# A change to a kernel

A Trainium2 kernel in raw Bass. Each change is traced through the code before it is run; then its result is given, and at the end why.

## The inputs

From the reference program:

~~~python
D_MODEL = 1024
BATCH = 1
SEQ = 128
DEPTH = 2
DEC_BATCH = 1
DEC_SEQ = 512
PAST_LEN = 128
GRID_W = 64
N_MIXERS = 2
N_ATTN_LAYERS = (DEPTH + 1) // 2
N_POOL_LAYERS = DEPTH // 2
HEAD_DIM = 128
N_HEADS = D_MODEL // HEAD_DIM
N_KV_HEADS = N_HEADS // 4
QKV_DIM = (N_HEADS + 2 * N_KV_HEADS) * HEAD_DIM
ROPE_THETA = 10000.0
Q_BLOCK = 128
POOL_WINDOWS = (2, 4, 8, 16)
N_POOL_GROUPS = len(POOL_WINDOWS)
POOL_GROUP_DIM = D_MODEL // N_POOL_GROUPS
N_EXPERTS = 16
CAPACITY_FACTOR = 2
D_FF_EXPERT = D_MODEL
N_MOD = 6
EPS = 1e-6
kernel_name = "hybrid_dit_attn_pool_ecmoe_step"
_drawn_inputs = setup_inputs
def setup_inputs(seed: int = 0) -> dict:
    key = jax.random.key(seed)
    ks = jax.random.split(key, 20)
    f32 = jnp.float32
    nrm = lambda k, shape, s: jax.random.normal(k, shape, f32) * s
    return {
        "x_prompt": nrm(ks[0], (BATCH, SEQ, D_MODEL), 1.0),
        "x_sample": nrm(ks[1], (DEC_BATCH, DEC_SEQ, D_MODEL), 1.0),
        "cache_k": nrm(ks[2], (DEC_BATCH, N_ATTN_LAYERS, PAST_LEN, N_KV_HEADS, HEAD_DIM), 1.0),
        "cache_v": nrm(ks[3], (DEC_BATCH, N_ATTN_LAYERS, PAST_LEN, N_KV_HEADS, HEAD_DIM), 1.0),
        "c": nrm(ks[4], (DEC_BATCH, D_MODEL), 1.0),
        "c_ctx": nrm(ks[5], (D_MODEL,), 1.0),
        "norm1": 1.0 + nrm(ks[6], (DEPTH, D_MODEL), 0.01),
        "norm2": 1.0 + nrm(ks[7], (DEPTH, D_MODEL), 0.01),
        "w_ada": nrm(ks[8], (DEPTH, D_MODEL, N_MOD * D_MODEL), D_MODEL ** -0.5),
        "b_ada": nrm(ks[9], (DEPTH, N_MOD * D_MODEL), 0.01),
        "w_qkv": nrm(ks[10], (N_ATTN_LAYERS, D_MODEL, QKV_DIM), D_MODEL ** -0.5),
        "q_norm": 1.0 + nrm(ks[11], (N_ATTN_LAYERS, HEAD_DIM), 0.01),
        "k_norm": 1.0 + nrm(ks[12], (N_ATTN_LAYERS, HEAD_DIM), 0.01),
        "w_o": nrm(ks[13], (N_ATTN_LAYERS, N_HEADS * HEAD_DIM, D_MODEL), (N_HEADS * HEAD_DIM) ** -0.5),
        "w_pool": nrm(ks[14], (N_POOL_LAYERS, N_POOL_GROUPS, POOL_GROUP_DIM, POOL_GROUP_DIM), POOL_GROUP_DIM ** -0.5),
        "pool_scale": 1.0 + nrm(ks[15], (N_POOL_LAYERS, D_MODEL), 0.1),
        "w_router": nrm(ks[16], (DEPTH, D_MODEL, N_EXPERTS), D_MODEL ** -0.5),
        "w_e_gate": nrm(ks[17], (DEPTH, N_EXPERTS, D_MODEL, D_FF_EXPERT), D_MODEL ** -0.5),
        "w_e_up": nrm(ks[18], (DEPTH, N_EXPERTS, D_MODEL, D_FF_EXPERT), D_MODEL ** -0.5),
        "w_e_down": nrm(ks[19], (DEPTH, N_EXPERTS, D_FF_EXPERT, D_MODEL), D_FF_EXPERT ** -0.5),
    }
def setup_inputs(seed=0):
    import zlib
    import numpy as np
    out = dict(_drawn_inputs(seed))
    spreads = {}
    factors = {'norm1': 4.55, 'q_norm': 6.544, 'k_norm': 6.173, 'norm2': 7.172}
    for name, (base, spread) in spreads.items():
        noise = np.random.default_rng([zlib.crc32(name.encode()), seed]).standard_normal(out[name].shape)
        drawn = base * np.exp(spread * noise) if base else spread * noise
        out[name] = __import__('jax').numpy.asarray(drawn.astype(out[name].dtype))
    for name, factor in factors.items():
        out[name] = (out[name] * factor).astype(out[name].dtype)
    return out
~~~

## The kernel

This version passes the check below. Parts that the changes do not touch are left out, as marked.

~~~python
from contextlib import ExitStack
import numpy as np
import concourse.bass as bass
from concourse import mybir
F32 = mybir.dt.float32
F32R = mybir.dt.float32r
ALU = mybir.AluOpType
ACT = mybir.ActivationFunctionType
AX = mybir.AxisListType
P = 128
D = 1024
KD = D // P
LAT, CTX = 512, 128
T = LAT + CTX
TT = T // P
LT = LAT // P
# ... lines 17 to 23 left out
CAP_L, CAP_C = 2 * LAT // NE, 2 * CTX // NE
# ... lines 25 to 27 left out
NMOD = 6
MC = NMOD * KD
# ... lines 30 to 34 left out
ZW = Z_C + CTX + PADZ
UC = 512
KH = KD // 2
FRING = 12
RRING, SRING = 4, 4
ROWS = (CAP, P)
SH1, SC1, G1, SH2, SC2, G2 = (KD * m for m in range(NMOD))
V_C, V_CTX, V_N1, V_N2, V_PS, V_Q, V_K, V_ROWS = 0, 8, 16, 32, 48, 56, 57, 58
T_ID, T_SWAP, T_IOTA, T_INV, T_COS, T_SIN, T_COLS = 0, 128, 256, 320, 832, 1344, 1856
# ... lines 44 to 59 left out
    sign = np.where(p % (2 * n) < n, f(-1), f(1))[:, None]
    tab[:, T_COS:T_COS + LAT] = np.cos(ang)
    tab[:, T_SIN:T_SIN + LAT] = np.sin(ang) * sign
    return tab
# ... lines 64 to 83 stand in the diff
            self.at[prefix + name] = (b, o[b], opens[b], f[b], fills[b], unit, UNITS // SRING)
            o[b] += 1
            f[b] += u is None
# ... lines 87 to 93 stand in the diff
GATHER_USES = [("XE0", 0, None), ("XE1", 1, None), ("XEc", 2, None)]
SPLITS = UNITS * NP
POOL_UNIT = SPLITS
def pair_uses(gather):
    uses = []
    for e in range(2):
        n = UNITS // 2 * e
        uses += [(f"G{e}0", 0, n + 1), (f"U{e}0", 1, n + 3)]
        if e == 0:
            uses += [("PT", 6, None), ("PTc", 7, None)]
        uses += [(f"G{e}1", 2, n + 5), (f"T{e}0", 4, None), (f"U{e}1", 3, n + 7)]
        uses += [(f"D{e}0", 5, n + 10), (f"T{e}1", 7, None), (f"D{e}1", 6, n + 11)]
    uses += GATHER_USES if gather else []
    uses += [(f"C{d}", b, None) for d, b in enumerate((4, 7, 3, 0, 1, 2, 4, 7))]
    return uses + [("Cc0", 5, None), ("Cc1", 6, None)]
def plan_psum(unit_of, base):
    u = PsumUses()
    def last_of(kind, n):
        return "front", unit_of[(kind, n)] + 1
    u.take("vec", 7)
    u.take("bada", 6)
    for n in range(2 * TT):
        u.take(f"x{n}", n % 6)
    def norm(i):
# ... lines 118 to 125 stand in the diff
            last = {5: ("qkv", 0), 9: ("qkv", 1)}.get(n)
            u.take(f"hc{n}", 2 * (n % 2) + 1, last_of(*last) if last else None)
        if n == 1:
            for m, b in enumerate((6, 0, 6)):
                u.take(f"v{m}", b, last_of("qkv", 2) if m == 2 else None)
        if 1 <= n <= len(HEADS):
            u.take(f"hsl{n - 1}", 4)
# ... lines 133 to 140 stand in the diff
        if n < NH * TT:
            u.take(f"S{n}", 2 * (n % 2))
        if 2 <= n < NH * TT + 2:
            u.take(f"T{n - 2}", 4)
        if n >= 3 and (n - 3) % TT >= TT - 2:
            u.take(f"O{n - 3}", 6)
    for d in range(KD):
        u.take(f"wol{d}", 2 * (d % 2))
        u.take(f"woc{d}", 2 * (d % 2) + 1, last_of("wo", d // 4) if d % 4 == 3 else None)
    for lay in range(2):
        if lay == 1:
            norm(2)
            for d in range(KD):
                u.take(f"pl{d}", 2 * (d % 2))
                u.take(f"pc{d}", 2 * (d % 2) + 1, ("raw", POOL_UNIT) if d == KD - 1 else None)
        norm(2 * lay + 1)
        u.take(f"rt{lay}", 2)
        for n in range(2 * TT):
            u.take(f"ht{lay}_{n}", 3 + n % 3)
# ... lines 160 to 162 left out
        for name, b, _ in GATHER_USES:
# ... lines 164 to 170 left out
def build(nc, a, out):
    front = weight_order()
    unit_of = {u: 2 * n for n, u in enumerate(front)}
    base = {0: 0, 1: POOL_UNIT + 1}
    use = plan_psum(unit_of, base)
    with ExitStack() as ctx:
        def sb(name, *shape):
            return ctx.enter_context(nc.sbuf_tensor(name, [P, *shape], F32))
        def sem(name):
            return ctx.enter_context(nc.semaphore(name))
        xT = sb("xT", KD, T)
        bufH = sb("bufH", KD * ZW)
        tab = sb("tab", T_COS)
        vec_rows = sb("vec_rows", P)
        bada_rows = sb("bada_rows", P)
        vec = sb("vec", V_ROWS)
        bada = sb("bada", 2 * MC)
        cond = sb("cond", KD, 2)
        mod = [sb(f"mod{i}", MC, 2) for i in range(2)]
        amp = [sb(f"amp{i}", KD, 2) for i in range(4)]
        gate_pool = sb("gate_pool", KD, 2)
        wr = sb("wr", 2, KD, NE)
        ones = sb("ones", P)
# ... lines 194 to 199 stand in the diff
        top8 = sb("top8", 8)
        free = [-(-nc.sbuf_base // 64) * 64]
        def place(name, at, *shape, dtype=F32):
            return nc.alloc_sbuf_tensor_at(name, [P, *shape], dtype, offset=at), at + 4 * int(np.prod(shape))
        slots_at = free[0]
        unit_bytes = 4 * KH * UC
        fring = [place(f"front{n}", slots_at + unit_bytes * n, KH, UC)[0] for n in range(FRING)]
        raw_w = [place(f"raw_w{n}", slots_at + unit_bytes * n, KH, UC)[0] for n in range(RRING)]
        split_w = [place(f"split_w{n}", slots_at + unit_bytes * (RRING + 2 * n), 2, KH, UC, dtype=F32R)[0]
                   for n in range(SRING)]
        shared_at = slots_at + unit_bytes * FRING
        bufQ, at = place("bufQ", shared_at, KD * T)
        bufS, at = place("bufS", at, 8704)
        xe, at = place("xe", shared_at, 2, 2 * KD * P + P, dtype=F32R)
        hT, at = place("hT", at, 2, KD, P, dtype=F32R)
        ye, at = place("ye", at, 2, D, dtype=F32R)
        ye_c, at = place("ye_c", at, 2, D, dtype=F32R)
        put, at = place("put", at, LAT, dtype=F32R)
        put_c, at = place("put_c", at, CTX, dtype=F32R)
        hid, at = place("hid", at, 2, UC)
        pick, at = place("pick", at, LT, 2, CAP_L)
        pick_c, at = place("pick_c", at, 2, CAP_C)
        pick_w, at = place("pick_w", at, 2, CAP_L)
        gates, at = place("gates", at, 4)
        ident, swap = tab[:, T_ID:T_ID + P], tab[:, T_SWAP:T_SWAP + P]
# ... lines 225 to 255 left out
        work = view(bufS, 6016, T)
        mask = view(bufS, 6656, T)
        cum = view(bufS, 7296, T)
        zeros = view(bufS, 7936, T)
# ... lines 260 to 266 stand in the diff
        def xe_ctx(part):
            full_rows = xe[:, part, :]
            return [full_rows[:, CAP_L:CAP_L + KD * P].rearrange("p (k c) -> p k c", c=P)[:, :, 0:CAP_C],
# ... lines 270 to 282 left out
        front_full = [sem(f"front_full{n}") for n in range(FRING)]
        front_used = [sem(f"front_used{n}") for n in range(FRING)]
        raw_full = [sem(f"raw_full{n}") for n in range(RRING)]
        raw_used = [sem(f"raw_used{n}") for n in range(RRING)]
        split_used = [sem(f"split_used{n}") for n in range(SRING)]
        rounded = sem("rounded")
        xeh_ready = sem("xeh_ready")
# ... lines 290 to 297 stand in the diff
        amp_ready = sem("amp_ready")
        nsq_ready = sem("nsq_ready")
        nsq_used = sem("nsq_used")
# ... lines 301 to 316 left out
        def full(name, i=0):
            _, _, _, n, per, unit, per_unit = use[name]
            if unit is None:
                return bank_full[use[name][0]], n + 1 + (per * i if per else 0)
            kind, u = unit
            sems = {"front": front_used, "raw": raw_used, "split": split_used}[kind]
            return sems[u % len(sems)], u // len(sems) + 1 + (per_unit * i if per_unit else 0)
# ... lines 324 to 326 left out
        def fills(name):
            return full(name)[0], 1
        def empties(name):
            return bank_empty[use[name][0]], 1
        def taken(name, i=0):
            s, v = empty(name, i)
            return s, v + 1
        def wait_empty(eng, name, i=0):
            s, v = empty(name, i)
            if not isinstance(v, int) or v > 0:
                eng.wait_ge(s, v)
# ... lines 338 to 345 left out
        def _(sp):
# ... lines 347 to 349 left out
            for n, (kind, m) in enumerate(front):
                for r in range(2):
                    u = 2 * n + r
                    if u >= FRING:
                        sp.wait_ge(front_used[u % FRING], u // FRING)
                    sp.dma_start(fring[u % FRING][:, :, :],
                                 unit_cols[kind](m)[P * KH * r:P * KH * (r + 1), :]
                                 .rearrange("(k p) n -> p k n", p=P)).then_inc(front_full[u % FRING], 16)
            def expert_units(lay, e0, first, i=0):
                for e in range(2):
                    for m, (w, c, r) in enumerate(EXPERT_UNITS):
                        u = base[lay] + UNITS // 2 * e + m + first
                        src = {"g": a["w_e_gate"], "u": a["w_e_up"], "d": a["w_e_down"]}[w]
                        if isinstance(i, int) and u < RRING:
                            last = (2 * len(front) - 1 - u) // FRING * FRING + u
                            sp.wait_ge(front_used[u], last // FRING + 1)
# ... lines 366 to 380 left out
            for t in range(TT):
                sp.wait_ge(*taken(f"y{2 * t}"))
                sp.wait_ge(*taken(f"y{2 * t + 1}"))
# ... lines 384 to 387 left out
        def _(pool):
            pool.wait_ge(*taken("v2"))
            pool.dma_start(out["new_v"][0, 0].rearrange("t h d -> t (h d)"),
                           V[:, TT, :]).then_inc(new_v_stored, 16)
            pool.wait_ge(*taken("newk"))
# ... lines 393 to 406 left out
        @block.tensor
        def _(pe):
            def front_unit(kind, n):
# ... lines 410 to 415 stand in the diff
            pe.wait_ge(ident_loaded, 16)
            pe.wait_ge(vec_loaded, 16 * 7)
            pe.transpose(bank("vec", 0, V_ROWS), vec_rows[0:V_ROWS, :],
                         ident[0:V_ROWS, 0:V_ROWS]).then_inc(*fills("vec"))
            pe.wait_ge(bada_loaded, 16)
            pe.transpose(bank("bada", 0, 2 * MC), bada_rows[0:2 * MC, :],
                         ident[0:2 * MC, 0:2 * MC]).then_inc(*fills("bada"))
            for t in range(TT):
                pe.wait_ge(x_loaded[t], 16)
                for half in range(2):
                    name = f"x{2 * t + half}"
                    wait_empty(pe, name)
                    for k in range(4):
                        kk = 4 * half + k
                        mm = pe.transpose(bank(name, P * k, P * (k + 1)),
                                          x_rows[:, t, P * kk:P * (kk + 1)], ident)
                    mm.then_inc(*fills(name))
            def norm_stats(i):
                wait_empty(pe, f"ssl{i}")
                wait_empty(pe, f"ssc{i}")
                for k in range(KD):
# ... lines 437 to 440 left out
                                   start=(k == 0), stop=(k == KD - 1))
                    if k == KD - 1:
                        ml.then_inc(*fills(f"ssl{i}"))
# ... lines 444 to 469 stand in the diff
                c = h if kind == "k" else h % 4
                w = front_unit("qkv", m)
                wait_empty(pe, f"hl{n}")
                wait_empty(pe, f"hc{n}")
                for k in range(KD):
# ... lines 475 to 480 left out
                    if kind == "q" and c == 3 and k == KH - 1:
                        mc.then_inc(*first_half_used("qkv", m))
                ml.then_inc(*fills(f"hl{n}"))
                mc.then_inc(*fills(f"hc{n}"))
            def values():
                w = front_unit("qkv", 2)
                for t in range(TT):
# ... lines 488 to 491 left out
                    for k in range(KD):
                        mm = pe.matmul(bank(name, o, o + NKV * HD), hA[:, k, P * t:P * (t + 1)],
                                       w(k)[:, NKV * HD:2 * NKV * HD], start=(k == 0), stop=(k == KD - 1))
                        if t == TT - 1 and k == KH - 1:
                            mm.then_inc(*first_half_used("qkv", 2))
                    if t % 2 == 1 or t == TT - 1:
                        mm.then_inc(*fills(name))
            def head_stats(n):
# ... lines 500 to 502 left out
                pe.matmul(bank(f"hsl{n}", 0, LAT), ones[:, :], sqh[:, n % 2, 0:LAT],
                          start=True, stop=True).then_inc(*fills(f"hsl{n}"))
                pe.matmul(bank(f"hsc{n}", 0, CTX), ones[:, :], sqh[:, n % 2, LAT:T],
                          start=True, stop=True).then_inc(*fills(f"hsc{n}"))
            def rotate(n):
# ... lines 508 to 511 left out
                pe.matmul(bank(f"rot{n}", 0, LAT), swap, raw[:, n % 2, 0:LAT],
                          start=True, stop=True).then_inc(*fills(f"rot{n}"))
            for n in range(len(HEADS) + 2):
                if n < len(HEADS):
                    project(n)
                if n == 1:
                    values()
                if 1 <= n <= len(HEADS):
# ... lines 520 to 527 stand in the diff
                mm = pe.transpose(bank("cachek", P * g, P * (g + 1)),
                                  cache_rows[:, HD * g:HD * (g + 1)], ident)
            mm.then_inc(*fills("cachek"))
            wait_empty(pe, "newk")
            pe.wait_ge(head_ready, NKV)
            for g in range(NKV):
                mm = pe.transpose(bank("newk", P * g, P * (g + 1)), kTc[:, g, :], ident)
            mm.then_inc(*fills("newk"))
            def scores(n):
# ... lines 537 to 542 left out
                if t < LT:
                    if n == 0:
                        pe.wait_ge(*taken("cachek"))
                        pe.wait_ge(*taken("v2"))
# ... lines 547 to 550 left out
                mm.then_inc(*fills(f"S{n}"))
            def probs_turn(n):
                wait_empty(pe, f"T{n}")
                pe.wait_ge(probs_ready, n + 1)
                for c in range(TT if n % TT < LT else 1):
                    mm = pe.transpose(bank(f"T{n}", P * c, P * (c + 1)),
                                      probs[:, n % 3, P * c:P * (c + 1)], ident)
                mm.then_inc(*fills(f"T{n}"))
            def weigh(n):
# ... lines 560 to 562 left out
                pe.wait_ge(*taken(f"T{n}"))
# ... lines 564 to 567 left out
                else:
                    mm = pe.matmul(bank(f"O{n}", 0, CTX), V[:, TT, HD * g:HD * (g + 1)], pTc[:, :],
                                   start=True, stop=True)
                mm.then_inc(*fills(f"O{n}"))
# ... lines 572 to 583 stand in the diff
                c = d % 4
                wait_empty(pe, f"wol{d}")
                wait_empty(pe, f"woc{d}")
                for h in range(NH):
# ... lines 588 to 591 left out
                    if c == 3 and h == KH - 1:
                        mc.then_inc(*first_half_used("wo", d // 4))
                ml.then_inc(*fills(f"wol{d}"))
                mc.then_inc(*fills(f"woc{d}"))
            def pool_products():
# ... lines 597 to 599 left out
                for k in range(KD):
# ... lines 601 to 610 left out
                    ml.then_inc(*fills(f"pl{k}"))
                    mc.then_inc(*fills(f"pc{k}"))
            def route(lay):
# ... lines 614 to 622 left out
                mm.then_inc(*fills(f"rt{lay}"))
                def turn_h(n):
# ... lines 625 to 630 left out
                    mm.then_inc(*fills(name))
# ... lines 632 to 638 left out
                mm.then_inc(*fills(f"afl{lay}"))
                pe.transpose(bank(f"afc{lay}", 0, P, NE), aff[:, LT, :], ident).then_inc(*fills(f"afc{lay}"))
# ... lines 641 to 647 left out
                mm.then_inc(*fills(f"sl{lay}"))
                pe.wait_ge(*taken(f"ht{lay}_{2 * TT - 1}"))
            def gather(L, n_pick, i=0):
                pe.wait_ge(pick_ready, n_pick)
                for half in range(2):
# ... lines 653 to 661 left out
                    mm.then_inc(*fills(name))
# ... lines 663 to 667 left out
                mm.then_inc(*fills(L + "XEc"))
            def expert_pair(lay, L, pair, i, last):
# ... lines 670 to 677 left out
                def three_passes(name, e, m, high, low, half, closes):
# ... lines 679 to 685 left out
                    if closes:
                        mm.then_inc(*fills(name))
                    else:
                        mm.then_inc(split_used[(first_s + m) % SRING], 1)
                def turn_hidden(e, half):
                    name = L + f"T{e}{half}"
                    wait_empty(pe, name, i)
                    pe.wait_ge(*taken(L + f"U{e}{half}", i))
# ... lines 694 to 696 left out
                    mm.then_inc(*fills(name))
                for e in range(2):
# ... lines 699 to 710 left out
                    if e == 0:
# ... lines 712 to 716 left out
                        mm.then_inc(*fills(L + "PT"))
# ... lines 718 to 723 left out
                        pe.matmul(bank(L + "PTc", CTX + 2, CTX + 4), wide, aff[:, LT, es],
                                  start=True, stop=True).then_inc(*fills(L + "PTc"))
# ... lines 726 to 728 left out
                    for c in range(2):
                        wait_empty(pe, L + f"D{e}{c}", i)
                        if c == 0:
                            pe.wait_ge(*taken(L + f"T{e}0", i))
# ... lines 733 to 737 left out
                    pe.wait_ge(*taken(L + f"T{e}1", i))
                    for c in range(2):
                        three_passes(L + f"D{e}{c}", e, n0 + 10 + c, hidden(0), hidden(1), 1, True)
                pe.wait_ge(*taken(L + "PTc", i))
                for d in range(KD):
                    name = L + f"C{d}"
                    wait_empty(pe, name, i)
                    if d % 4 == 0:
                        pe.wait_ge(*taken(L + f"D1{d // 4}", i))
                    pe.matmul(bank(name, 0, LAT), ye[:, 0, P * d:P * (d + 1)], put[:, :], start=True, stop=False)
                    pe.matmul(bank(name, 0, LAT), ye[:, 1, P * d:P * (d + 1)], put[:, :],
                              start=False, stop=True).then_inc(*fills(name))
                for half in range(2):
# ... lines 751 to 758 left out
                    mm.then_inc(*fills(name))
# ... lines 760 to 767 left out
            pe.wait_ge(*taken("L1zCc1"))
            for n in range(2 * TT):
# ... lines 770 to 775 left out
                mm.then_inc(*fills(name))
        @block.scalar
        def _(act):
            act.dma_start(ident, a["tables"][:, T_ID:T_ID + P]).then_inc(ident_loaded, 16)
            rows = [(V_C, V_CTX, a["c"].rearrange("a (k p) -> (a k) p", p=P)),
# ... lines 781 to 785 left out
            for lo, hi, src in rows:
                act.dma_start(vec_rows[lo:hi, :], src).then_inc(vec_loaded, 16)
# ... lines 788 to 797 left out
            act.wait_ge(*taken("vec"))
            nc.scalar.activation(cond[:, :, :].rearrange("p k t -> p t k"),
                                 vec[:, V_C:V_N1].rearrange("p (t k) -> p t k", t=2),
                                 ACT.Silu).then_inc(cond_ready, 1)
            for n in range(1, 2 * TT, 2):
                act.wait_ge(*full(f"x{n}"))
                nc.scalar.copy(xT[:, 4:8, P * (n // 2):P * (n // 2 + 1)],
                               bank(f"x{n}", 0, 512).rearrange("p (k t) -> p k t", k=4)
                               ).then_inc(*empties(f"x{n}"))
            def norm(i, dst):
                lay, second = i // 2, i % 2
                for k in range(KD):
                    if k >= 2:
                        act.wait_ge(nsq_used, (KD - 1) * i + k - 1)
                    if i == 0 and k == 0:
                        act.wait_ge(*taken("x8"))
                        act.wait_ge(*taken("x9"))
                    if i == 1:
                        act.wait_ge(*taken(f"woc{k}"))
                    if i == 2 and k == 0:
                        act.wait_ge(*taken("L0zCc1"))
                    if i == 3:
                        act.wait_ge(*taken(f"pc{k}"))
                    nc.scalar.activation(sq[:, k % 2, :], xT[:, k, :], ACT.Square).then_inc(nsq_ready, 1)
                act.wait_ge(*full(f"ssl{i}"))
                if i == 0:
                    act.wait_ge(consts_set, 2)
                nc.scalar.activation(rstd[:, 0:LAT], bank(f"ssl{i}", 0, LAT), ACT.Sqrt,
                                     bias=eps[:, :], scale=1.0 / D).then_inc(*empties(f"ssl{i}"))
# ... lines 827 to 832 stand in the diff
                    lat, ctx_ = dst(k)
# ... lines 834 to 840 stand in the diff
                        name = f"v{m}"
                        act.wait_ge(*full(name))
                        if m < 2:
                            nc.scalar.copy(V[:, 2 * m:2 * m + 2, :],
                                           bank(name, 0, 512).rearrange("p (t c) -> p t c", t=2)
                                           ).then_inc(*empties(name))
                        else:
                            nc.scalar.copy(V[:, TT, :], bank(name, 0, NKV * HD)).then_inc(*empties(name))
                if 1 <= n <= len(HEADS):
                    m = n - 1
                    act.wait_ge(*full(f"hsl{m}"))
                    nc.scalar.activation(rrh[:, m % 2, 0:LAT], bank(f"hsl{m}", 0, LAT), ACT.Sqrt,
                                         bias=eps[:, :], scale=1.0 / HD).then_inc(*empties(f"hsl{m}"))
                    act.wait_ge(*full(f"hsc{m}"))
                    nc.scalar.activation(rrh[:, m % 2, LAT:T], bank(f"hsc{m}", 0, CTX), ACT.Sqrt,
                                         bias=eps[:, :], scale=1.0 / HD).then_inc(*empties(f"hsc{m}"))
# ... lines 857 to 862 stand in the diff
                nc.scalar.activation(probs[:, n % 3, 0:w], bank(f"S{n}", 0, w), ACT.Exp,
                                     bias=stat[:, 4 + n % 4:5 + n % 4], scale=HD ** -0.5,
                                     accum_out=stat[:, 8 + n % 4:9 + n % 4]).then_inc(*empties(f"S{n}"))
            def keep_turned(n):
                act.wait_ge(*full(f"T{n}"))
                t = n % TT
                if t < LT:
                    nc.scalar.copy(pT[:, :, P * t:P * (t + 1)],
                                   bank(f"T{n}", 0, KEYS).rearrange("p (c q) -> p c q", q=P)
                                   ).then_inc(*empties(f"T{n}"))
                else:
                    nc.scalar.copy(pTc[:, :], bank(f"T{n}", 0, CTX)).then_inc(*empties(f"T{n}"))
            for n in range(NH * TT + 2):
                if n < NH * TT:
# ... lines 877 to 882 stand in the diff
                if looped or s >= SRING:
                    act.wait_ge(split_used[s % SRING], s // SRING + (UNITS // SRING * i if looped else 0))
                nc.scalar.copy(split_w[s % SRING][:, 0, :, :], raw_w[r % RRING][:, :, :]).then_inc(rounded, 1)
            def keep_tokens(L, i=0):
                act.wait_ge(*full(L + "XEc", i))
                for e, dst in enumerate(xe_ctx(0)):
                    ins = nc.scalar.copy(dst, bank(L + "XEc", 0, KD * SEL_C)
                                         .rearrange("p (k e s) -> p k e s", e=2, k=KD)[:, :, e, :])
                ins.then_inc(xeh_ready, 1)
                for half in (1, 0):
                    nc.scalar.copy(xe_lat(0, half), bank(L + f"XE{half}", 0, 512)
                                   .rearrange("p (k e s) -> p e k s", e=2, k=4)).then_inc(xeh_ready, 1)
            def after_unit(lay, L, pair, m, i, last):
                e, j = m // (UNITS // 2), m % (UNITS // 2)
                if j in (1, 5):
                    name = L + f"G{e}{j // 5}"
                    act.wait_ge(*full(name, i))
                    nc.scalar.activation(hid[0:ROWS[e], j // 5, :], bank(name, 0, UC, ROWS[e]),
                                         ACT.Silu).then_inc(*empties(name))
                if m == 3:
                    act.wait_ge(*full(L + "PT", i))
                    nc.scalar.copy(put[:, :], bank(L + "PT", 0, LAT)).then_inc(*empties(L + "PT"))
                    act.wait_ge(*full(L + "PTc", i))
                    nc.scalar.copy(gates[:, :], bank(L + "PTc", CTX, CTX + 4))
                    nc.scalar.copy(put_c[:, :], bank(L + "PTc", 0, CTX)).then_inc(*empties(L + "PTc"))
                if j in (5, 8):
                    half = int(j == 8)
                    name = L + f"T{e}{half}"
                    act.wait_ge(*full(name, i))
# ... lines 912 to 915 left out
                if j in (10, 11):
                    c = j - 10
                    name = L + f"D{e}{c}"
                    act.wait_ge(*full(name, i))
                    if j == 10 and e == 0:
                        act.wait_ge(*taken(L + "PTc", i))
# ... lines 922 to 938 left out
            for lay in range(2):
# ... lines 940 to 942 left out
                act.wait_ge(*taken(f"rt{lay}"))
                nc.scalar.activation(slot[:, :, :], aff[:, :, :], ACT.Exp).then_inc(aexp_ready, 1)
                for n in range(2 * TT):
                    name = f"ht{lay}_{n}"
                    act.wait_ge(*full(name))
                    nc.scalar.copy(h_rows[:, n // 2, 512 * (n % 2):512 * (n % 2 + 1)],
                                   bank(name, 0, 512)).then_inc(*empties(name))
# ... lines 950 to 953 left out
            for n in range(1, 2 * TT, 2):
                act.wait_ge(*full(f"y{n}"))
                nc.scalar.copy(y_rows[:, n // 2, 512:1024], bank(f"y{n}", 0, 512)).then_inc(*empties(f"y{n}"))
        @block.vector
        def _(dve):
# ... lines 959 to 965 left out
            dve.wait_ge(*full("vec"))
            nc.vector.tensor_copy(vec[:, :], bank("vec", 0, V_ROWS)).then_inc(*empties("vec"))
            dve.wait_ge(*full("bada"))
            nc.vector.tensor_copy(bada[:, :], bank("bada", 0, 2 * MC)).then_inc(*empties("bada"))
            for n in range(0, 2 * TT, 2):
                dve.wait_ge(*full(f"x{n}"))
                nc.vector.tensor_copy(xT[:, 0:4, P * (n // 2):P * (n // 2 + 1)],
                                      bank(f"x{n}", 0, 512).rearrange("p (k t) -> p k t", k=4)
                                      ).then_inc(*empties(f"x{n}"))
            def take_mod(name, lay, c0, c1):
                dve.wait_ge(*full(name))
                if name == "ada0a":
                    dve.wait_ge(*taken("bada"))
                nc.vector.tensor_tensor(
                    mod[lay][:, c0:c1, :], bank(name, 2 * c0, 2 * c1).rearrange("p (c t) -> p c t", t=2),
                    bada[:, MC * lay + c0:MC * lay + c1].unsqueeze(2).to_broadcast([P, c1 - c0, 2]),
                    ALU.add).then_inc(*empties(name))
                dve.wait_ge(*taken(name))
            def set_amp(i):
                lay, second = i // 2, i % 2
                sc = SC2 if second else SC1
                g = (V_N2 if second else V_N1) + KD * lay
                own(nc.vector.scalar_tensor_tensor(
                    out=amp[i][:, :, :], in0=mod[lay][:, sc:sc + KD, :], scalar=1.0,
                    in1=vec[:, g:g + KD].unsqueeze(2).to_broadcast([P, KD, 2]), op0=ALU.add, op1=ALU.mult))
            def norm(i, dst):
                dve.wait_ge(*taken(f"ssl{i}"))
                dve.wait_ge(*taken(f"ssc{i}"))
                own(nc.vector.reciprocal(rstd[:, :], rstd[:, :]))
                for k in range(KD):
                    lat, ctx_ = dst(k)
                    nc.vector.scalar_tensor_tensor(out=lat, in0=xT[:, k, 0:LAT], scalar=amp[i][:, k, 0:1],
                                                   in1=rstd[:, 0:LAT], op0=ALU.mult, op1=ALU.mult)
# ... lines 999 to 1004 stand in the diff
            norm(0, lambda k: (hA[:, k, 0:LAT], hA[:, k, LAT:T]))
            def head_dst(n):
                kind, h = HEADS[n]
                return (kT[:, h, 0:LAT], kTc[:, h, :]) if kind == "k" else (qT[:, h, 0:LAT], qT[:, h, LAT:T])
            def take_head(n):
                dve.wait_ge(*full(f"hl{n}"))
                nc.vector.tensor_copy(raw[:, n % 2, 0:LAT], bank(f"hl{n}", 0, LAT)).then_inc(*empties(f"hl{n}"))
                dve.wait_ge(*full(f"hc{n}"))
                nc.vector.tensor_copy(raw[:, n % 2, LAT:T], bank(f"hc{n}", 0, CTX)).then_inc(*empties(f"hc{n}"))
                nc.vector.engine_nop().then_inc(raw_ready, 1)
            def norm_head(n):
                g = V_K if HEADS[n][0] == "k" else V_Q
                dve.wait_ge(*taken(f"hsl{n}"))
                dve.wait_ge(*taken(f"hsc{n}"))
# ... lines 1019 to 1025 left out
            def finish_head(n):
# ... lines 1027 to 1029 left out
                dve.wait_ge(*full(f"rot{n}"))
                dve.wait_ge(hnorm_ready, n + 1)
                nc.vector.tensor_tensor(dst, raw[:, n % 2, 0:LAT], cos, ALU.mult)
                nc.vector.tensor_tensor(sqh[:, n % 2, 0:LAT], bank(f"rot{n}", 0, LAT), sin,
                                        ALU.mult).then_inc(*empties(f"rot{n}"))
# ... lines 1035 to 1049 stand in the diff
            dve.wait_ge(*full("newk"))
            nc.vector.tensor_copy(new_k[:, :], bank("newk", 0, NKV * HD)).then_inc(*empties("newk"))
            def tile_max(n):
                w = KEYS if n % TT < LT else CTX
                dve.wait_ge(*full(f"S{n}"))
# ... lines 1055 to 1057 left out
            def tile_probs(n):
                w = KEYS if n % TT < LT else CTX
                dve.wait_ge(*taken(f"S{n}"))
                own(nc.vector.reciprocal(stat[:, 12 + n % 4:13 + n % 4], stat[:, 8 + n % 4:9 + n % 4]))
                nc.vector.tensor_scalar(probs[:, n % 3, 0:w], probs[:, n % 3, 0:w],
                                        stat[:, 12 + n % 4:13 + n % 4], None, ALU.mult
                                        ).then_inc(probs_ready, 1)
            for n in range(NH * TT + 4):
                if n < NH * TT:
                    tile_max(n)
                if 1 <= n <= NH * TT:
                    tile_probs(n - 1)
                m = n - 4
                if m >= 0 and m % TT >= LT - 1:
                    lo, hi = (0, LAT) if m % TT == LT - 1 else (LAT, T)
                    dve.wait_ge(*full(f"O{m}"))
                    nc.vector.tensor_copy(oT[:, m // TT, lo:hi],
                                          bank(f"O{m}", 0, hi - lo)).then_inc(*empties(f"O{m}"))
            take_mod("ada1", 1, 0, MC)
            set_amp(2)
            set_amp(3)
            own(nc.vector.tensor_tensor(gate_pool[:, :, :], mod[1][:, G1:G1 + KD, :],
                                        vec[:, V_PS:V_PS + KD].unsqueeze(2).to_broadcast([P, KD, 2]), ALU.mult))
            def add_mixed(k, lat, ctx_, gate):
                dve.wait_ge(*full(lat))
                nc.vector.scalar_tensor_tensor(out=xT[:, k, 0:LAT], in0=bank(lat, 0, LAT), scalar=gate[:, k, 0:1],
                                               in1=xT[:, k, 0:LAT], op0=ALU.mult, op1=ALU.add
                                               ).then_inc(*empties(lat))
                dve.wait_ge(*full(ctx_))
                nc.vector.scalar_tensor_tensor(out=xT[:, k, LAT:T], in0=bank(ctx_, 0, CTX),
                                               scalar=gate[:, k, 1:2], in1=xT[:, k, LAT:T],
                                               op0=ALU.mult, op1=ALU.add).then_inc(*empties(ctx_))
            for k in range(KD):
                add_mixed(k, f"wol{k}", f"woc{k}", mod[0][:, G1:G1 + KD, :])
            def pool_windows():
                for lo, hi in ((0, Z_L), (Z_L + LAT, Z_C), (Z_C + CTX, ZW)):
                    nc.vector.memset(Z[:, :, lo:hi], 0.0)
                norm(2, lambda k: (Z[:, k, Z_L:Z_L + LAT], Z[:, k, Z_C:Z_C + CTX]))
                for g, w in enumerate(WINDOWS):
# ... lines 1097 to 1100 left out
                    src, lo, hi, reach = z, 1, ZW, 0
                    for s in range(g + 1):
# ... lines 1103 to 1107 left out
                        lo, hi = lo + reach, hi - reach
# ... lines 1109 to 1123 left out
            def route(lay):
                logits = bank(f"rt{lay}", 0, TT * NE).rearrange("p (t e) -> p t e", e=NE)
                dve.wait_ge(*full(f"rt{lay}"))
                own(nc.vector.tensor_reduce(rmax[:, 0, :], logits, AX.X, ALU.max))
                nc.vector.tensor_tensor(aff[:, :, :], logits, rmax[:, 0, :].unsqueeze(2).to_broadcast([P, TT, NE]),
                                        ALU.subtract).then_inc(*empties(f"rt{lay}"))
# ... lines 1130 to 1135 left out
                dve.wait_ge(*full(f"afl{lay}"))
                nc.vector.tensor_copy(work[0:NE, 0:LAT], bank(f"afl{lay}", 0, LAT, NE)).then_inc(*empties(f"afl{lay}"))
                dve.wait_ge(*full(f"afc{lay}"))
                nc.vector.tensor_copy(work[0:NE, LAT:T], bank(f"afc{lay}", 0, CTX, NE)).then_inc(*empties(f"afc{lay}"))
                dve.wait_ge(*taken(f"afl{lay}"))
                dve.wait_ge(*taken(f"afc{lay}"))
# ... lines 1142 to 1150 left out
                dve.wait_ge(*full(f"sl{lay}"))
                nc.vector.tensor_copy(slot[:, :, :], bank(f"sl{lay}", 0, TT * NE)
                                      .rearrange("p (t e) -> p t e", e=NE)).then_inc(*empties(f"sl{lay}"))
                dve.wait_ge(*taken(f"sl{lay}"))
# ... lines 1155 to 1178 left out
            def keep_tokens(L, n, i=0):
# ... lines 1180 to 1184 left out
                ins.then_inc(*empties(L + "XEc"))
                for j, half in enumerate((1, 0)):
                    dve.wait_ge(xeh_ready, n + 2 + j)
                    name = L + f"XE{half}"
                    nc.vector.tensor_tensor(xe_lat(1, half), bank(name, 0, 512)
                                            .rearrange("p (k e s) -> p e k s", e=2, k=4),
                                            xe_lat(0, half).bitcast(F32), ALU.subtract).then_inc(*empties(name))
            def after_unit(lay, L, pair, m, i, last):
                e, j = m // (UNITS // 2), m % (UNITS // 2)
                gp = NP * lay + pair
                if j in (3, 7):
                    half = j // 7
                    name = L + f"U{e}{half}"
                    dve.wait_ge(*full(name, i))
                    dve.wait_ge(*taken(L + f"G{e}{half}", i))
                    h = hid[0:ROWS[e], half, :]
                    nc.vector.tensor_tensor(h, bank(name, 0, UC, ROWS[e]), h, ALU.mult).then_inc(*empties(name))
                if j in (5, 8):
# ... lines 1203 to 1205 left out
                    nc.vector.tensor_tensor(hT[:, 1, 4 * half:4 * half + 4, 0:ROWS[e]],
                                            bank(name, 0, 4 * ROWS[e]).rearrange("p (k s) -> p k s", k=4),
                                            hT[:, 0, 4 * half:4 * half + 4, 0:ROWS[e]].bitcast(F32),
                                            ALU.subtract).then_inc(*empties(name))
                if m == 9 and not last:
                    dve.wait_ge(*full(L + "PTc", i))
# ... lines 1212 to 1214 left out
                if j in (10, 11):
# ... lines 1216 to 1224 left out
                    ins.then_inc(*empties(name))
# ... lines 1226 to 1294 left out
~~~

## The check

Each version is built for the chip and then run in the instruction-level simulator with its race detector on. The run must end, and the outputs must be finite and agree with the reference within bounds. A version can fail by a data race, a semaphore race, a deadlock, NaN or inf, wrong values, a read of memory that it has not written, or a refusal by the build. The simulator fills memory that was never written with NaN and refuses most reads of bytes that still belong to an earlier tile.

## Change 1, to the kernel above

~~~diff
--- before.py
+++ after.py
@@ -64,20 +64,19 @@
 def weight_order():
     u = [("ada0", n) for n in range(6)] + [("qkv", 2), ("qkv", 0)]
     u += [("ada0", n) for n in range(6, 10)] + [("qkv", 1)]
-    u += [("ada0", 10), ("ada0", 11), ("ada1", 0), ("ada1", 1)]
-    u += [("ada1", n) for n in range(2, 12)] + [("wo", 0), ("wo", 1)]
+    u += [("ada0", 10), ("ada0", 11)] + [("ada1", n) for n in range(12)] + [("wo", 0), ("wo", 1)]
     return u
 class PsumUses:
     def __init__(self):
-        self.opened, self.filled = [0] * 8, [0] * 8
+        self.opened, self.filled = [0] * 9, [0] * 9
         self.at = {}
     def take(self, name, bank, unit=None):
         self.at[name] = (bank, self.opened[bank], 0, self.filled[bank], 0, unit, 0)
         self.opened[bank] += 1
         self.filled[bank] += unit is None
     def loop(self, prefix, uses, trips, base):
-        opens = [sum(b == bank for _, b, _ in uses) for bank in range(8)]
-        fills = [sum(b == bank and u is None for _, b, u in uses) for bank in range(8)]
+        opens = [sum(b == bank for _, b, _ in uses) for bank in range(9)]
+        fills = [sum(b == bank and u is None for _, b, u in uses) for bank in range(9)]
         o, f = list(self.opened), list(self.filled)
         for name, b, u in uses:
             unit = None if u is None else ("split", base + u)
@@ -87,7 +86,9 @@
         self.opened = [c + trips * n for c, n in zip(self.opened, opens)]
         self.filled = [c + trips * n for c, n in zip(self.filled, fills)]
 HEADS = [("k", 0), ("k", 1)] + [("q", h) for h in range(NH)]
-ADA_AFTER_HEAD = {2: (0, 6), 3: (0, 7), 4: (0, 8), 5: (0, 9), 6: (0, 10), 7: (0, 11), 8: (1, 0), 9: (1, 1)}
+ADA_AFTER_HEAD = {n: n + 4 for n in range(2, 8)}
+ADA_TILES = (3, 3, 2)
+BANK_5B = 8
 EXPERT_UNITS = ([(w, c, r) for c in range(2) for w in "gu" for r in range(2)]
                 + [("d", c, r) for r in range(2) for c in range(2)])
 UNITS = 2 * len(EXPERT_UNITS)
@@ -118,8 +119,12 @@
         u.take(f"ssl{i}", 0)
         u.take(f"ssc{i}", 1)
     norm(0)
-    u.take("ada0a", 7, last_of("ada0", 3))
-    u.take("ada0b", 7, last_of("ada0", 11))
+    u.take("ada0a", BANK_5B)
+    u.take("ada0b", BANK_5B)
+    u.take("ada1", BANK_5B)
+    for lay in range(2):
+        for n in range(NMOD * D // UC):
+            u.take(f"row{lay}_{n}", 7, last_of(f"ada{lay}", n))
     for n in range(len(HEADS) + 2):
         if n < len(HEADS):
             u.take(f"hl{n}", 2 * (n % 2))
@@ -133,8 +138,6 @@
             u.take(f"hsc{n - 1}", 5)
         if n >= 2:
             u.take(f"rot{n - 2}", 6)
-        if n == 8:
-            u.take("ada1", 7, last_of("ada1", 11))
     u.take("cachek", 5)
     u.take("newk", 4)
     for n in range(NH * TT + 3):
@@ -194,6 +197,7 @@
         eps = sb("eps", 1)
         new_k = sb("new_k", NKV * HD)
         stat = sb("stat", 16)
+        ada_row = sb("ada_row", 2, UC)
         rmax = sb("rmax", 3, TT)
         aff = sb("aff", TT, NE)
         slot = sb("slot", TT, NE)
@@ -260,7 +264,8 @@
         psum = ctx.enter_context(nc.psum_tensor("psum", [P, 8 * 512], F32))
         def bank(name, lo, hi, rows=P):
             b = use[name][0]
-            return psum[0:rows, 512 * b + lo:512 * b + hi]
+            at = 512 * b if b != BANK_5B else 512 * 5 + 256
+            return psum[0:rows, at + lo:at + hi]
         def xe_lat(part, half):
             v = xe[:, part, 0:2 * (KD * P + CAP_L)].rearrange("p (e x) -> p e x", e=2)
             return v[:, :, 4 * P * half:4 * P * (half + 1)].rearrange("p e (k c) -> p e k c", c=P)[:, :, :, 0:CAP_L]
@@ -290,8 +295,8 @@
         zeros_set = sem("zeros_set")
         hTh_ready = sem("hTh_ready")
         yeh_ready = sem("yeh_ready")
-        bank_full = [sem(f"bank_full{b}") for b in range(8)]
-        bank_empty = [sem(f"bank_empty{b}") for b in range(8)]
+        bank_full = [sem(f"bank_full{b}") for b in range(9)]
+        bank_empty = [sem(f"bank_empty{b}") for b in range(9)]
         dve_step = sem("dve_step")
         consts_set = sem("consts_set")
         cond_ready = sem("cond_ready")
@@ -410,6 +415,9 @@
                 u = unit_of[(kind, n)]
                 for r in range(2):
                     pe.wait_ge(front_full[(u + r) % FRING], 16 * ((u + r) // FRING + 1))
+                return unit_chunk(kind, n)
+            def unit_chunk(kind, n):
+                u = unit_of[(kind, n)]
                 return lambda k: fring[(u + k // KH) % FRING][:, k % KH, :]
             def first_half_used(kind, n):
                 return front_used[unit_of[(kind, n)] % FRING], 1
@@ -444,26 +452,39 @@
                         mc.then_inc(*fills(f"ssc{i}"))
                     else:
                         mc.then_inc(nsq_used, 1)
-            def ada_unit(lay, n):
-                kind = f"ada{lay}"
-                w = front_unit(kind, n)
+            def ada_rows(lay, n, k0=0, k1=KD):
+                kind, name = f"ada{lay}", f"row{lay}_{n}"
+                if k0 == 0:
+                    wait_empty(pe, name)
+                    w = front_unit(kind, n)
+                else:
+                    w = unit_chunk(kind, n)
+                for k in range(k0, k1):
+                    mm = pe.matmul(bank(name, 0, UC, 2), cond[:, k, :], w(k), start=(k == 0), stop=(k == KD - 1))
+                    if k == KH - 1:
+                        mm.then_inc(*first_half_used(kind, n))
+                if k1 == KD:
+                    mm.then_inc(*fills(name))
+            def ada_turn(lay, n):
                 name = "ada1" if lay else ("ada0a" if n < 4 else "ada0b")
                 if n == 0 or (lay == 0 and n == 4):
                     wait_empty(pe, name)
-                if lay == 0 and n == 0:
-                    pe.wait_ge(cond_ready, 1)
+                pe.wait_ge(*taken(f"row{lay}_{n}"))
                 for c in range(UC // P):
                     at = 2 * (4 * n + c)
-                    for k in range(KD):
-                        mm = pe.matmul(bank(name, at, at + 2), w(k)[:, P * c:P * (c + 1)],
-                                       cond[:, k, :], start=(k == 0), stop=(k == KD - 1))
-                        if c == UC // P - 1 and k == KH - 1:
-                            mm.then_inc(*first_half_used(kind, n))
-                mm.then_inc(front_used[(unit_of[(kind, n)] + 1) % FRING], 1)
+                    mm = pe.transpose(bank(name, at, at + 2), ada_row[0:2, n % 2, P * c:P * (c + 1)], ident[0:2, 0:2])
+                if n == 11 or (lay == 0 and n == 3):
+                    mm.then_inc(*fills(name))
             pe.wait_ge(consts_set, 2)
             norm_stats(0)
+            pe.wait_ge(cond_ready, 1)
+            pe.wait_ge(*taken("x5"))
             for n in range(6):
-                ada_unit(0, n)
+                ada_rows(0, n)
+                if n in (1, 2, 3, 5):
+                    ada_turn(0, n - 1)
+                if n == 3:
+                    ada_turn(0, 3)
             def project(n):
                 kind, h = HEADS[n]
                 m = 2 if kind == "k" else h // 4
@@ -520,8 +541,10 @@
                     head_stats(n - 1)
                 if n >= 2:
                     rotate(n - 2)
+                if n - 1 in ADA_AFTER_HEAD or n == 1:
+                    ada_turn(0, 5 if n == 1 else ADA_AFTER_HEAD[n - 1])
                 if n in ADA_AFTER_HEAD:
-                    ada_unit(*ADA_AFTER_HEAD[n])
+                    ada_rows(0, ADA_AFTER_HEAD[n])
             pe.wait_ge(cache_loaded, 32)
             wait_empty(pe, "cachek")
             for g in range(NKV):
@@ -572,12 +595,16 @@
             for n in range(NH * TT + 3):
                 if n < NH * TT:
                     scores(n)
+                unit, part = n // 3, n % 3
+                if part == 0 and 1 <= unit <= 12:
+                    ada_turn(1, unit - 1)
                 if 2 <= n < NH * TT + 2:
                     probs_turn(n - 2)
+                if unit < 12:
+                    k0 = sum(ADA_TILES[:part])
+                    ada_rows(1, unit, k0, k0 + ADA_TILES[part])
                 if n >= 3 and (n - 3) % TT >= TT - 2:
                     weigh(n - 3)
-                if n % 4 == 1 and n // 4 < 10:
-                    ada_unit(1, 2 + n // 4)
             pe.wait_ge(*taken(f"O{NH * TT - 1}"))
             for d in range(KD):
                 w = front_unit("wo", d // 4)
@@ -827,6 +854,8 @@
                 act.wait_ge(*full(f"ssc{i}"))
                 nc.scalar.activation(rstd[:, LAT:T], bank(f"ssc{i}", 0, CTX), ACT.Sqrt,
                                      bias=eps[:, :], scale=1.0 / D).then_inc(*empties(f"ssc{i}"))
+                if i == 0:
+                    keep_row(0, 4)
                 sh = SH2 if second else SH1
                 for k in range(KD):
                     act.wait_ge(nscaled, KD * i + k + 1)
@@ -834,7 +863,12 @@
                     nc.scalar.activation(lat, lat, ACT.Identity, bias=mod[lay][:, sh + k, 0:1])
                     nc.scalar.activation(ctx_, ctx_, ACT.Identity,
                                          bias=mod[lay][:, sh + k, 1:2]).then_inc(h_ready, 1)
+            def keep_row(lay, n):
+                name = f"row{lay}_{n}"
+                act.wait_ge(*full(name))
+                nc.scalar.copy(ada_row[0:2, n % 2, :], bank(name, 0, UC, 2)).then_inc(*empties(name))
             norm(0, lambda k: (hA[:, k, 0:LAT], hA[:, k, LAT:T]))
+            keep_row(0, 5)
             for n in range(len(HEADS) + 2):
                 if n == 1:
                     for m in range(3):
@@ -857,6 +891,8 @@
                 if n < len(HEADS):
                     act.wait_ge(raw_ready, n + 1)
                     nc.scalar.activation(sqh[:, n % 2, :], raw[:, n % 2, :], ACT.Square).then_inc(hsq_ready, 1)
+                if n in ADA_AFTER_HEAD:
+                    keep_row(0, ADA_AFTER_HEAD[n])
             def expo(n):
                 w = KEYS if n % TT < LT else CTX
                 act.wait_ge(nmax_ready, n + 1)
@@ -877,6 +913,8 @@
                     expo(n)
                 if n >= 2:
                     keep_turned(n - 2)
+                if n % 3 == 2 and n // 3 < 12:
+                    keep_row(1, n // 3)
             def round_unit(lay, m, i=0, looped=False):
                 s, r = SPLITS * lay + m, base[lay] + m
                 act.wait_ge(raw_full[r % RRING], 16 * (r // RRING + 1) + (16 * (UNITS // RRING) * i if looped else 0))
@@ -999,6 +1037,10 @@
                     nc.vector.scalar_tensor_tensor(out=ctx_, in0=xT[:, k, LAT:T], scalar=amp[i][:, k, 1:2],
                                                    in1=rstd[:, LAT:T], op0=ALU.mult, op1=ALU.mult
                                                    ).then_inc(nscaled, 1)
+            for n in range(4):
+                name = f"row0_{n}"
+                dve.wait_ge(*full(name))
+                nc.vector.tensor_copy(ada_row[0:2, n % 2, :], bank(name, 0, UC, 2)).then_inc(*empties(name))
             take_mod("ada0a", 0, 0, G1)
             set_amp(0)
             dve.wait_ge(*taken("x9"))
@@ -1035,15 +1077,14 @@
                 dve.wait_ge(*taken(f"rot{n}"))
                 nc.vector.tensor_tensor(dst, dst, sqh[:, n % 2, 0:LAT], ALU.add).then_inc(head_ready, 1)
             for n in range(len(HEADS) + 2):
-                if n == 8:
-                    take_mod("ada0b", 0, G1, MC)
-                    set_amp(1)
                 if n >= 2:
                     finish_head(n - 2)
                 if n < len(HEADS):
                     take_head(n)
                 if 1 <= n <= len(HEADS):
                     norm_head(n - 1)
+            take_mod("ada0b", 0, G1, MC)
+            set_amp(1)
             dve.wait_ge(*full("cachek"))
             nc.vector.tensor_copy(kT[:, :, LAT:KEYS], bank("cachek", 0, NKV * HD)
                                   .rearrange("p (g t) -> p g t", g=NKV)).then_inc(*empties("cachek"))
~~~

### Trace

1. The diff, hunk by hunk.
 - `weight_order`: the same list in a shorter spelling. `PsumUses` counts nine banks.
 - `ADA_AFTER_HEAD` becomes {2:6, ..., 7:11}; `ADA_TILES=(3,3,2)`; `BANK_5B=8`.
 - Plan: `ada0a`, `ada0b` and `ada1` move to pseudo-bank 8; 24 `row` uses go to bank 7; the old `ada1` take is removed.
 - SBUF: `ada_row` [128,2,512] fp32. `bank()` maps 8 to bank 5, column 256. Nine semaphores of each bank kind.
 - PE: `unit_chunk`, `ada_rows`, `ada_turn`; calls in the preface, head loop and attention loop.
 - ACT: `keep_row` for (0,4), (0,5), (0,6..11), (1,0..11).
 - DVE: copies of rows 0..3; `take_mod("ada0b")` moves behind the head loop.

2. Weight order. Old: ada0 10, 11, ada1 0, 1, then 2..11. New: the same. There are 29 entries and 58 half-units.

3. Ring counts. Does each half-unit still increment `front_used` once? `ada_rows` increments the first half at `k == KH - 1` = 3. The tiles cover k 0-2, 3-5 and 6-7, so k=3 falls in part 1. The second half is incremented by `fills(name)`, which resolves to `last_of` = unit+1. Entry `("ada0", 6)` has units 16 and 17, slots 4 and 5, released by `ada0` 2. Entry `("ada0", 10)` has units 26 and 27, slots 2 and 3, released by project(5) before the PE needs it at n=6. `ada1` 3 has units 36 and 37, slots 0 and 1, released by qkv 1. The load order causes no cycle.

4. Bank 7. `vec` opens it, so `row0_0` waits for one empty and `row0_n` for n+1. DVE releases rows 0..3 and ACT the rest, each behind its own `full`. The row plan order equals the PE order, and no head or attention use lies in bank 7. The interleaved accumulation of `ada1` parts has bank 7 to itself, so no other `start` clears its bits. Closed.

5. Does `ada_row[n % 2]` get overwritten early? Preface PE order: rows0, rows1, turn0, rows2, turn1, rows3, turn2, turn3, rows4, rows5, turn4. Row 2 goes to slot 0 only after `full(row0_2)`, and turn0 precedes rows2; the Trainium skill's TensorE page states that matmuls complete in program order. Row 3 follows turn1, row 4 follows turn2, row 5 follows turn3. Head trip 1 runs turn5; trip 2 runs rows6; trip 3 runs turn6 then rows7; trip 8 runs turn11. Attention: turn(1,u-1) at n=3u precedes the completion of rows(1,u) at 3u+2. The last turn, 11, is at n=36, inside 43 trips. Closed.

6. Preface deadlock? turn3 needs DVE's row 3 copy and fills `ada0a` (value 1). DVE takes it, then turn4 passes `wait_empty("ada0b")`. rows5 needs ACT's `keep_row(0,4)`, which sits after both sqrt instructions and before any `nscaled` wait, so DVE is not needed there. `keep_row` is defined before `norm(0, ...)` is called. No cycle.

7. Head loop deadlock? ACT trip n waits for `row0_{n+4}` after its Square. PE trip n writes that row after head_stats(n-1), which needs squares already issued. In attention, ACT trip 3u+2 waits for part 2 of rows(1,u), which follows probs_turn(3u); expo(3u+2) and DVE's normalisation do not need it. Closed.

8. Bytes in bank 5. The `ada` columns are 256+0..95 of bank 5. `x5` used all 512 columns; `pe.wait_ge(*taken("x5"))` closes that. `hsc` uses 0..127 and `cachek` 0..255. `T{n}` starts in bank 4 with up to 640 columns, so it uses bank 5 columns 0..127. None overlap. Later `ht0_2` covers all of bank 5, but route(0) depends on DVE's residual additions, which follow `take_mod("ada1")`. The `start=True` of `hsc` clears bits, not data, and the transposes do not accumulate across it. Values survive.

9. Two engines in bank 5 at once? The Trainium skill's PSUM page says any two engines touching one bank and quadrant together collide even at disjoint columns, and names TensorE write against ScalarE read. Pseudo-bank 8 has its own semaphores, so nothing links it to bank 5.
 PE head trip 3: project(3), head_stats(2) writes `hsc2` in bank 5, rotate(1), then `ada_turn(0, 6)` writes bank 5 columns 256 and up on all 128 partitions. Its only printed wait is `taken("row0_6")`, met at the end of ACT trip 2. ACT reads `bank(f"hsc{m}", 0, CTX)` with m=2 in trip 3, after that release. The read and the transposes both follow the `hsc2` fill, and neither waits for the other.
 Does rotate(1) order them? Its waits are in lines left out, but the data it consumes is head 1's, which needs `hsc1` and not `hsc2`. The printed lines supply no order. Trip 1 is the same: `ada_turn(0, 5)` waits only for `row0_5`, while ACT reads `hsc0`.

10. Correction of scope: is attention exposed too? At n=3u, turn(1,u-1) waits for keep_row(1,u-1), issued by ACT at trip 3u-1 after keep_turned(3u-3). T{3u-3} is the last one filled, because probs_turn(3u-2) comes after the turn. ACT is strict FIFO, so attention is ordered at bank level. The head loop lacks this property.

11. `cachek`. PE waits for `hsc9` to be empty and writes bank 5 columns 0..255; DVE then runs `take_mod("ada0b")`, reading columns 288..351 of bank 5, before it waits for `full("cachek")`. Nothing orders the transposes against that read: a second pair.

12. `take_mod("ada1")` reads bank 5 after O39. The last T was already turned, and the `wo` products use banks 0..3. No collision.

13. Space. Named tensors without xT and bufH: 3328+512+512+232+384+64+768+256+64+1024+512+4+1024+64+4096+60+320+320+32 = 13576. xT adds 20480, the ring 98304, bufQ 20480, bufS 34816: 187656. bufH is 32 bytes times ZW; ZW is 640 plus unprinted padding, about 22000. The total near 209700 is below about 208 KiB.

14. Operands. The stationary operand has 2 columns, the moving one 512 fp32, the output one bank on 2 partitions. Each transpose takes [2,128] with a 2x2 identity and gives [128,2]. All are legal, and the rows are written before they are read.

15. Weighing. Counts, buffers and values hold. The remaining fault is the bank sharing: the ACT read of `hsc0` against the PE transposes of `ada_turn(0, 5)` is met first, with trips 3 to 8 and the `cachek` pair behind it. It is unordered by every printed line. Whether the two actually overlap depends on timing, since the rotate matmul sits between from trip 3 on. The forecast is a PSUM bank conflict, with real room for a pass if only overlapping bytes or exact cycles are judged.

Verdict before the run: it fails with a data race (chance of passing: 42 in 100).

### Result

The version failed with a data race.

~~~text
PsumBankConflict: PSUM bank conflict (core 0): Activation READ(psum) and the earlier PE WRITE(psum) both use PSUM bank 5, partitions 0-31, and nothing orders them: the earlier instruction is PE instruction #204 and engine Activation is only synchronized with PE instructions through #200.
Prior Instruction I-881 :  PE Matmult out=[dt.float32@psum_set+2862:[[4096, 128], [1, 2]]] in=[dt.float32@tab_set:[[832, 2], [1, 2]], dt.float32@ada_row_set+896:[[1024, 2], [1, 128]]] start_tensor_calc=True stop_tensor_calc=True is_transpose=True tile_size=(32, 128) tile_position=(0, 0) 
Current Instruction I-4561 : ACT Activation wait:S[bank_full5]>=2 out=[dt.float32@bufS_70_set+7168:[[8704, 128], [1, 128]]] in=[dt.float32@psum_set+2560:[[4096, 128], [1, 128]], dt.float32@eps_set:[[1, 128], [1, 1]], 0.0078125, 0] func=ActivationFunctionType.Sqrt  update:S[bank_empty5]++1
~~~

## Trying a fix

Step 9 found this fault and step 11 its twin at `cachek`. Column 2862 is 2560+256+46, the last transpose of `ada_turn(0, 5)`, PE #204; scale 0.0078125 and `bank_full5` at 2 mark ACT's read of `hsc0`. PE must first wait for bank 5's reader.

~~~diff
--- before.py
+++ after.py
@@ -543,4 +543,5 @@
                     rotate(n - 2)
                 if n - 1 in ADA_AFTER_HEAD or n == 1:
+                    pe.wait_ge(*taken(f"hsc{n - 1}"))
                     ada_turn(0, 5 if n == 1 else ADA_AFTER_HEAD[n - 1])
                 if n in ADA_AFTER_HEAD:
@@ -548,4 +549,5 @@
             pe.wait_ge(cache_loaded, 32)
             wait_empty(pe, "cachek")
+            pe.wait_ge(*taken("ada0b"))
             for g in range(NKV):
                 mm = pe.transpose(bank("cachek", P * g, P * (g + 1)),
~~~

Each head turn now follows ACT's `hsc{n-1}` read, and the next `hsc` fill follows the turn. The `cachek` transposes follow DVE's `ada0b` read. ACT reaches its read without that turn, and DVE needs no `cachek` before `take_mod("ada0b")`, so no cycle appears. Increments and space are unchanged. Attention is ordered by `keep_row` behind `keep_turned`. A pass is likely; a second fault hidden in left-out lines is the main risk. Chance of passing: 86 in 100.

The patched version passed the check.

The run confirms that the two added waits together satisfy the check; the patched version was not run on a chip. It cures the fault rather than quieting the check: the PE now holds each head-loop turn until ACT has released `hsc{n - 1}`, and the `cachek` transposes until DVE has released `ada0b`. The change stays whole. Given up is any overlap of a turn, and of the PE work queued behind it, with that ACT read. No run tested the `cachek` wait alone.

## Why change 1 failed

The rule, from the Trainium skill's PSUM page and the check's message, is that two engines using one bank and quadrant need an order between them, even at disjoint columns.

Before the change the `ada0` sums sat in bank 7, apart from the `hsc` uses in bank 5. Each use's release then counted on the `bank_empty` semaphore of the bank that the plan gave it.

A run on a chip can go wrong: the page measured collisions of TensorE writes with ScalarE reads, giving error 1004 and wrong reads, if the two overlap in time. That overlap is not run here.

The trace in hindsight. Step 9 decided it, and step 15 ranked the reported pair first. The message settles step 15's doubt: missing order alone is refused, whatever the timing. Step 11's second pair, `take_mod("ada0b")` against `cachek`, stands in the printed code but was not reported; the patched version orders it with its own wait. Step 9's remark on rotate(1) rested on left-out waits, and step 13's "about 22000" for `bufH` was a guess at unprinted padding; neither bears on the reported pair.

To carry over. When a change puts a second use into an occupied PSUM bank, check every two accesses by different engines to the same quadrant of that bank for an order, not only the columns.
